# A change to a kernel

A Trainium2 kernel in Tile for eight cores. Each change is traced through the code before it is run; then its result is given, and at the end why.

## The inputs

From the reference program:

~~~python
D_MODEL = 2048
BATCH = 1
SEQ = 512
DEPTH = 1
N_MIXERS = 3
HEAD_DIM = 64
N_HEADS = D_MODEL // HEAD_DIM
N_KV = N_HEADS // 8
GQA_GROUP = N_HEADS // N_KV
Q_DIM = N_HEADS * HEAD_DIM
KV_DIM = N_KV * HEAD_DIM
ATTN_SCALE = HEAD_DIM ** -0.5
BLOCK = 128
SWA_WINDOW = 128
DIL_PATTERNS = ((128, 1), (512, 4), (2048, 16))
N_DIL = len(DIL_PATTERNS)
IDX_HEADS = 16
IDX_DIM = 64
TOPK_MAX = 256
D_FF = 256 * math.ceil(8 * D_MODEL / (3 * 256))
DEEPNORM_ALPHA = (2 * DEPTH) ** 0.25
DEEPNORM_BETA = (8 * DEPTH) ** -0.25
LN_EPS = 1e-5
A_IN = Q_DIM + 2 * KV_DIM
B_IN = N_DIL * (Q_DIM + 2 * KV_DIM)
C_SPLITS = (Q_DIM, Q_DIM + KV_DIM, Q_DIM + 2 * KV_DIM,
            Q_DIM + 2 * KV_DIM + IDX_HEADS * IDX_DIM,
            Q_DIM + 2 * KV_DIM + IDX_HEADS * IDX_DIM + IDX_DIM)
C_IN = C_SPLITS[-1] + IDX_HEADS
kernel_name = 'hybrid_swa_dilated_dsa_deepnorm'
_drawn_inputs = setup_float32
def setup_float32(seed: int = 0) -> dict:
    key = jax.random.key(0)
    ks = jax.random.split(key, 12)
    n_a, n_b, n_c = (_n_layers_of(m) for m in range(N_MIXERS))
    def nrm(k, shape, scale):
        return jax.random.normal(k, shape, jnp.float32) * scale
    out_scale = Q_DIM ** -0.5 * DEEPNORM_BETA
    return {
        'x': nrm(ks[0], (BATCH, SEQ, D_MODEL), 1.0),
        'a_w_in': nrm(ks[1], (n_a, D_MODEL, A_IN), D_MODEL ** -0.5),
        'a_sinks': nrm(ks[2], (n_a, N_HEADS), 0.5),
        'a_w_out': nrm(ks[3], (n_a, Q_DIM, D_MODEL), out_scale),
        'b_w_in': nrm(ks[4], (n_b, D_MODEL, B_IN), D_MODEL ** -0.5),
        'b_w_out': nrm(ks[5], (n_b, Q_DIM, D_MODEL), out_scale),
        'c_w_in': nrm(ks[6], (n_c, D_MODEL, C_IN), D_MODEL ** -0.5),
        'c_w_out': nrm(ks[7], (n_c, Q_DIM, D_MODEL), out_scale),
        'ln_g': 1.0 + nrm(ks[8], (DEPTH, 2, D_MODEL), 0.02),
        'ln_b': nrm(ks[9], (DEPTH, 2, D_MODEL), 0.02),
        'ffn_w_gate_up': nrm(ks[10], (DEPTH, D_MODEL, 2 * D_FF), D_MODEL ** -0.5),
        'ffn_w_down': nrm(ks[11], (DEPTH, D_FF, D_MODEL), D_FF ** -0.5 * DEEPNORM_BETA),
    }
def setup_float32(seed=0):
    import zlib
    import numpy as np
    out = dict(_drawn_inputs(seed))
    spreads = {}
    factors = {'a_sinks': 3.987}
    for name, (base, spread) in spreads.items():
        noise = np.random.default_rng([zlib.crc32(name.encode()), seed]).standard_normal(out[name].shape)
        drawn = base * np.exp(spread * noise) if base else spread * noise
        out[name] = __import__('jax').numpy.asarray(drawn.astype(out[name].dtype))
    for name, factor in factors.items():
        out[name] = (out[name] * factor).astype(out[name].dtype)
    return out
def setup_inputs():
    return {k: jnp.asarray(v).astype(jnp.bfloat16) for k, v in setup_float32(0).items()}
~~~

## The kernel

This version passes the check below.

~~~python
import numpy as np
import concourse.bass as bass
from concourse import mybir
BF = mybir.dt.bfloat16
F32 = mybir.dt.float32
A = mybir.AluOpType
F = mybir.ActivationFunctionType
AX = mybir.AxisListType
ALPHA = float(2.0 ** 0.25)
EPS = 1e-5
D = 2048
KC = 16
NQ = 4
ALL = [list(range(8))]
def input_shard_spec():
    eight = ("core_a", "core_b", "hbm")
    return {
        "a_sinks": (None, eight),
        "a_w_out": (None, None, eight),
        "ffn_w_down": (None, None, eight),
    }
def kernel(tc, ins, outs):
    with tc.manual_schedule():
        _body(tc, ins, outs)
def _body(tc, ins, outs):
    nc = tc.nc
    x, w_in, sinks = ins["x"], ins["a_w_in"], ins["a_sinks"]
    w_out, w_gu, w_dn = ins["a_w_out"], ins["ffn_w_gate_up"], ins["ffn_w_down"]
    ln_g, ln_b = ins["ln_g"], ins["ln_b"]
    out = outs[0]
    slopes_np = (2.0 ** (-8.0 * np.arange(1, 33) / 32)).astype(np.float32).reshape(8, 4)
    slopes_d = nc.inline_tensor(slopes_np, name="alibi_slopes")
    def bs(q):
        return slice(q * 128, (q + 1) * 128)
    def kp(ap):
        return ap.rearrange("(k p) c -> p k c", p=128)
    def after(inst, dep):
        tc.add_manual_dep(inst.ins, dep.ins.name, mybir.DependencyInfo(mybir.DependencyClass.Sync, mybir.DependencyReason.DATA), reason="load order")
    with (
        tc.sbuf_pool(name="w", bufs=1) as wp,
        tc.sbuf_pool(name="c", bufs=1) as cp,
        tc.sbuf_pool(name="t", bufs=2) as tp,
        tc.sbuf_pool(name="cc", bufs=1) as ccp,
        tc.psum_pool(name="ps", bufs=1) as pp,
    ):
        def ps(shape, dt, tag):
            return pp.tile(shape, dt, name="ps_" + tag, tag=tag, bufs={"tr": 2, "sc": 2, "mm": 3, "st": 1}[tag])
        oTa = ccp.tile([128, NQ * 2048], BF, name="oTa")
        oT = [oTa[:, 2048 * q:2048 * q + 2048].rearrange("p (r c f) -> p r c f", r=8, c=2) for q in range(NQ)]
        zT = ccp.tile([128, NQ, KC, 130], BF, name="zT")
        st = ccp.tile([128, 2, 8, 4], F32, name="st")
        hTa = ccp.tile([128, 40, 512], BF, name="hTa")
        hT = [hTa[:, 8 * j:8 * j + 8, :] for j in range(5)]
        x0T = hTa[:, 0:4, :].rearrange("p a (s c) -> p (a s) c", s=4)
        xaT = [None] + [hTa[:, 4 * q:4 * q + 4, :].rearrange("p a (g k t) -> p (a g) k t", g=2, t=16) for q in range(1, NQ)]
        hTt = ccp.tile([128, 8, 256], BF, name="hTt")
        st2 = ccp.tile([128, NQ, 8, 6], F32, name="st2")
        wkv = hTa[:, 36:40, :].rearrange("p a (s c) -> p (a s) c", s=4).rearrange("p (s k) c -> p s k c", k=2)
        yall = [oTa[:, 2048 * t:2048 * t + 2048].rearrange("p (r f) -> p r f", r=8) for t in range(NQ)]
        shared = [oTa[:], zT[:], st[:], hTa[:], hTt[:], st2[:]]
        with tc.collective(replica_groups=ALL, shared_outs=shared, sems=31) as cc:
            sems = list(cc.sems)
            def send(dst, src, pat, kind="repeat"):
                s = sems.pop(0)
                inc = cc.remote_dma_broadcast_einops(dst, src, remote_sem=s, **{kind: pat})
                cc.wait_inc(s, inc, acquire=[dst])
            def ld(o, i, eng=None):
                return (eng or nc.sync).dma_start(out=o, in_=i)
            front_cm = tc.sbuf_pool(name="front", bufs=1)
            fp = front_cm.__enter__()
            wq = fp.tile([128, KC, 256], BF, name="wq")
            wo = fp.tile([128, KC, 256], BF, name="wo")
            wg = wp.tile([128, KC, 640], BF, name="wg")
            wu = wp.tile([128, KC, 640], BF, name="wu")
            wt = wp.tile([128, KC, 256], BF, name="wt")
            wuf = wu[:].rearrange("p k c -> p (k c)")
            kvr = wuf[:, 0:1024].rearrange("p (k c) -> p k c", k=2)
            kvd = wuf[:, 1024:3072].rearrange("p (s k c) -> p s k c", s=8, k=2)
            wtf = wt[:].rearrange("p k c -> p (k c)")
            x0 = wtf[:, 0:2048]
            xo = wtf[0:48, 2048:4096]
            ld(x0, x[0, 0:128, :])
            sp = nc.sync.partition_id()
            ld(kvr, w_in[0, bass.ds(sp * 256, 256), 2048:2560].rearrange("(k p) c -> p k c", p=128))
            ld(xo, x[0, 128:512, :].rearrange("(t r) f -> t r f", r=8)[:, bass.ds(sp, 1), :].rearrange("t r f -> t (r f)"))
            for i in range(4):
                ld(wq[:, 4 * i:4 * i + 4, :], kp(w_in[0, 512 * i:512 * i + 512, bass.ds(sp * 256, 256)]))
            ap_ = nc.scalar.partition_id()
            slope = cp.tile([128, 4], F32, name="slope")
            ld(slope[:], slopes_d[bass.ds(ap_, 1), :].rearrange("a h -> (a h)").partition_broadcast(128), nc.scalar)
            sk_b = cp.tile([128, 4], BF, name="sk_b")
            ld(sk_b[:], sinks[0, :].partition_broadcast(128), nc.scalar)
            warm = cp.tile([128, 512], BF, name="warm")
            nc.vector.memset(warm[:], 0.0)
            ident_b = cp.tile([128, 128], BF, name="ident_b")
            nc.vector.memset(ident_b[:], 0.0)
            nc.gpsimd.affine_select(out=ident_b[:], in_=ident_b[:], compare_op=A.not_equal, fill=1.0, base=0, pattern=[[-1, 128]], channel_multiplier=1)
            ones_b = cp.tile([128, 128], BF, name="ones_b")
            nc.vector.memset(ones_b[:], 1.0)
            mhalf = cp.tile([128, 2], F32, name="mhalf")
            nc.vector.memset(mhalf[:], -0.5)
            dm = cp.tile([128, 256], F32, name="dm")
            nc.gpsimd.iota(dm[:], pattern=[[-1, 256]], base=128, channel_multiplier=1, allow_small_or_imprecise_dtypes=True)
            nc.gpsimd.affine_select(out=dm[:], in_=dm[:], compare_op=A.is_ge, fill=1e30, base=128, pattern=[[-1, 256]], channel_multiplier=1)
            nc.gpsimd.affine_select(out=dm[:], in_=dm[:], compare_op=A.is_ge, fill=1e30, base=-1, pattern=[[1, 256]], channel_multiplier=-1)
            bias = cp.tile([128, 4, 256], F32, name="bias")
            sink = cp.tile([128, 4], F32, name="sink")
            qT = cp.tile([128, 2, 512], BF, name="qT")
            kvT = cp.tile([128, 512], BF, name="kvT")
            kT2 = cp.tile([128, 512], BF, name="kT2")
            v = cp.tile([128, NQ, 64], BF, name="v")
            def xr(q, k):
                return x0T[:, k, :] if q == 0 else xaT[q][:, :, k, :]
            def xo_view(ap, q):
                return ap if q == 0 else ap.rearrange("p (t r) -> p r t", t=16)
            qps, kps, vps, att, pts, ptp, ops, ons, ots, sps = ({} for _ in range(10))
            marks = {}
            HO = [0, 2, 1, 3]
            def qproj0():
                p = [ps([128, 128], F32, "mm") for c in range(2)]
                for k in range(KC):
                    for c in range(2):
                        nc.tensor.matmul(p[c][:], lhsT=wq[:, k, c * 128:(c + 1) * 128], rhs=xr(0, k), start=(k == 0), stop=(k == KC - 1))
                for c in range(2):
                    nc.scalar.activation(out=qT[:, c, bs(0)], in_=p[c][:], func=F.Copy, scale=-0.125)
            def qproj(q, c):
                if c == 0:
                    qps[q] = ps([128, 2, 128], F32, "mm")
                for k in range(KC):
                    nc.tensor.matmul(xo_view(qps[q][:, c, :], q), lhsT=wq[:, k, c * 128:(c + 1) * 128], rhs=xr(q, k), start=(k == 0), stop=(k == KC - 1))
            def q_evac(q):
                nc.scalar.activation(out=qT[:, :, bs(q)], in_=qps[q][:], func=F.Copy, scale=-0.125)
            def kvproj(q):
                p = kps[q] = ps([128, 128], F32, "mm")
                for k in range(KC):
                    nc.tensor.matmul(xo_view(p[:], q), lhsT=wkv[:, k // 2, k % 2, :], rhs=xr(q, k), start=(k == 0), stop=(k == KC - 1))
            def kv_evac(q):
                nc.vector.tensor_copy(kvT[:, bs(q)], kps[q][:])
            def k_dup(q):
                nc.scalar.copy(kT2[64:128, bs(q)], kvT[0:64, bs(q)])
            def vtrans(q):
                vps[q] = ps([128, 64], BF, "st")
                nc.tensor.transpose(vps[q][:], kvT[64:128, bs(q)], ident_b[64:128, 64:128])
            def v_evac(q):
                nc.vector.tensor_copy(v[:, q, :], vps[q][:])
            class Att:
                pass
            def smm(n):
                a = att[n] = Att()
                a.k0 = 0 if n else 1
                a.W = (2 - a.k0) * 128
                ks = slice((n - 1 + a.k0) * 128, (n + 1) * 128)
                a.s = tp.tile([128, 4, 256], F32, name="s_sb")
                a.nm = tp.tile([128, 4], F32, name="nm")
                a.den = tp.tile([128, 4], F32, name="den")
                a.es = tp.tile([128, 4], F32, name="es")
                a.r = tp.tile([128, 4], F32, name="r")
                a.pb = tp.tile([128, 4, 256], BF, name="pb")
                a.ps = [ps([128, 2, 256], F32, "sc") for j in range(2)]
                for h in HO:
                    j = h % 2
                    nc.tensor.matmul(a.ps[j][:, h // 2, 0:a.W], lhsT=qT[64 * j:64 * j + 64, h // 2, bs(n)], rhs=(kT2 if j else kvT)[64 * j:64 * j + 64, ks], start=True, stop=True)
            def smin(n, i):
                a, h = att[n], HO[i]
                nc.vector.tensor_tensor_reduce(out=a.s[:, h, 0:a.W], in0=a.ps[h % 2][:, h // 2, 0:a.W], in1=bias[:, h, a.k0 * 128:256], scale=1.0,
                                               scalar=sink[:, h:h + 1], op0=A.add, op1=A.min, accum_out=a.nm[:, h:h + 1])
            def sexp(n, i):
                a, h = att[n], HO[i]
                nc.scalar.activation(out=a.pb[:, h, 0:a.W], in_=a.s[:, h, 0:a.W], func=F.Exp, scale=-1.0, bias=a.nm[:, h:h + 1], accum_out=a.den[:, h:h + 1])
            def es_sub(n):
                a = att[n]
                nc.vector.tensor_tensor(out=a.es[:], in0=a.nm[:], in1=sink[:], op=A.subtract)
            def es_exp(n):
                a = att[n]
                nc.scalar.activation(out=a.es[:], in_=a.es[:], func=F.Exp)
            def rcp(n):
                a = att[n]
                nc.vector.tensor_tensor(out=a.r[:], in0=a.den[:], in1=a.es[:], op=A.add)
                nc.vector.reciprocal(out=a.r[:], in_=a.r[:])
            def ptrans(n, kb):
                a = att[n]
                p = ptp[n, kb] = ps([128, 4, 128], BF, "tr")
                for h in HO:
                    nc.tensor.transpose(p[:, h, :], a.pb[:, h, (kb - a.k0) * 128:(kb - a.k0 + 1) * 128], ident_b[:])
            def pt_evac(n, kb):
                pts[n, kb] = tp.tile([128, 4, 128], BF, name=f"pt{kb}")
                (nc.scalar.copy if kb else nc.vector.tensor_copy)(pts[n, kb][:], ptp[n, kb][:])
            def pv(n):
                k0 = att[n].k0
                p = ops[n] = ps([128, 4, 64], F32, "st")
                for h in range(4):
                    for kb in range(k0, 2):
                        nc.tensor.matmul(p[:, h, :], lhsT=pts[n, kb][:, h, :], rhs=v[:, n - 1 + kb, :], start=(kb == k0), stop=(kb == 1))
            def o_norm(n):
                ons[n] = tp.tile([128, 4, 64], BF, name="on")
                nc.vector.tensor_tensor(out=ons[n][:], in0=ops[n][:], in1=att[n].r[:].unsqueeze(2).to_broadcast([128, 4, 64]), op=A.mult)
            def otrans(n):
                ots[n] = ps([128, 2, 128], BF, "st")
                for c in range(2):
                    nc.tensor.transpose(ots[n][:, c, :], ons[n][:, 2 * c:2 * c + 2, :].rearrange("p h d -> p (h d)"), ident_b[:])
            oos = {}
            def o_evac(n):
                oos[n] = tp.tile([128, 2, 128], BF, name="oo")
                marks["oo", n] = nc.scalar.copy(oos[n][:], ots[n][:])
            def o_send(n):
                send(oT[n], oos[n][:], "R p c f -> S p R c f")
            vpid = nc.vector.partition_id()
            bc = cp.tile([128, NQ, 2, 128], F32, name="bc")
            ax1 = cp.tile([128, NQ, 2, 128], BF, name="ax1")
            zk = [cp.tile([128, 2, 128], BF, name=f"zk{q}") for q in range(NQ)]
            gbc = cp.tile([128, 36], F32, name="gbc")
            gba = cp.tile([128, 4], F32, name="gba")
            ops_ = {}
            def outproj(q, c):
                if c == 0:
                    ops_[q] = ps([128, 2, 128], F32, "mm")
                p = ops_[q]
                if True:
                    for k in range(KC):
                        nc.tensor.matmul(p[:, c, :], lhsT=wo[:, k, c * 128:(c + 1) * 128], rhs=oT[q][:, k // 2, k % 2, :], start=(k == 0), stop=(k == KC - 1))
            z2s = {}
            zgs = {}
            sos = {}
            def zpost(q):
                p = ops_[q]
                z = zk[q]
                if q == 0:
                    nc.vector.scalar_tensor_tensor(out=z[:], in0=x0T[:, bass.ds(vpid * 2, 2), :], scalar=ALPHA, in1=p[:], op0=A.mult, op1=A.add)
                else:
                    for c in range(2):
                        nc.vector.scalar_tensor_tensor(out=z[:, c, :].rearrange("p (t r) -> p r t", t=16), in0=xaT[q][:, :, bass.ds(vpid * 2 + c, 1), :].rearrange("p r k t -> p r (k t)"),
                                                       scalar=ALPHA, in1=p[:, c, :].rearrange("p (t r) -> p r t", t=16), op0=A.mult, op1=A.add)
                zg = tp.tile([128, 2, 128], BF, name="zg")
                for c in range(2):
                    marks["z", q] = nc.vector.tensor_scalar(out=zg[:, c, :], in0=z[:, c, :], scalar1=gbc[:, 32 + c:33 + c], scalar2=None, op0=A.mult)
                zgs[q] = zg
            def z_send(q):
                send(zT[:, q, :, 0:128].rearrange("p (r c) f -> p r c f", c=2), zgs[q][:], "R p c f -> S p R c f")
            def z_square(q):
                z = zk[q]
                z2s[q] = tp.tile([128, 2, 128], BF, name="z2")
                if q < 2:
                    nc.gpsimd.tensor_tensor(out=z2s[q][:], in0=z[:], in1=z[:], op=A.mult)
                else:
                    nc.scalar.activation(out=z2s[q][:], in_=z[:], func=F.Square)
            def stats(q):
                z, z2 = zk[q], z2s[q]
                sp_ = sps[q] = ps([128, 2], F32, "sc" if q < 2 else "mm")
                for c in range(2):
                    nc.tensor.matmul(sp_[:, 0:1], lhsT=z[:, c, :], rhs=ones_b[:, 0:1], start=(c == 0), stop=(c == 1))
                for c in range(2):
                    nc.tensor.matmul(sp_[:, 1:2], lhsT=z2[:, c, :], rhs=ones_b[:, 0:1], start=(c == 0), stop=(c == 1))
            def s_evac(q):
                if q % 2 == 0:
                    sos[q // 2] = tp.tile([128, 4], F32, name="so")
                marks["s", q] = nc.vector.tensor_copy(sos[q // 2][:, 2 * (q % 2):2 * (q % 2) + 2], sps[q][:])
            def s_send(q):
                send(st[:, q // 2], sos[q // 2][:], "R p f -> S p R f")
            dgs = {}
            def ln1(q):
                mv = tp.tile([128, 2, 2], F32, name="mv")
                nc.vector.tensor_reduce(out=mv[:], in_=st[:, q // 2].rearrange("p r (q f) -> p q f r", f=2), axis=AX.X, op=A.add)
                nc.vector.tensor_scalar(out=mv[:], in0=mv[:], scalar1=1.0 / D, scalar2=None, op0=A.mult)
                t = tp.tile([128, 2], F32, name="t1")
                nc.vector.tensor_tensor(out=t[:], in0=mv[:, :, 0], in1=mv[:, :, 0], op=A.mult)
                rs = tp.tile([128, 2], F32, name="rs1")
                nc.vector.scalar_tensor_tensor(out=rs[:], in0=mv[:, :, 1], scalar=EPS, in1=t[:], op0=A.add, op1=A.subtract)
                nc.gpsimd.tensor_tensor(out=mv[:, :, 1], in0=rs[:], in1=mhalf[:], op=A.pow)
                hi = tp.tile([128, 2, 2], BF, name="hi")
                nc.vector.tensor_copy(hi[:], mv[:])
                lo = tp.tile([128, 2, 2], F32, name="lo")
                nc.vector.tensor_tensor(out=lo[:], in0=mv[:], in1=hi[:], op=A.subtract)
                hif = tp.tile([128, 2, 2], F32, name="hif")
                nc.vector.tensor_copy(hif[:], hi[:])
                for qq in range(2):
                    dg = tp.tile([128, 2, 2, 128], BF, name="dg")
                    for a, src in enumerate((hif, lo)):
                        for i in range(2):
                            nc.vector.tensor_scalar(out=dg[:, a, i, :], in0=ident_b[:], scalar1=src[:, qq, i:i + 1], scalar2=None, op0=A.mult)
                    dgs[q + qq] = dg
            def ln1_bc(q0):
                for q in (q0, q0 + 1):
                    dg = dgs[q]
                    p = ps([128, 2, 128], F32, "tr")
                    for a in range(2):
                        nc.tensor.matmul(p[:], lhsT=ones_b[:], rhs=dg[:, a], start=(a == 0), stop=(a == 1))
                    nc.scalar.copy(bc[:, q], p[:])
            def resid(q):
                for c in range(2):
                    t2 = tp.tile([128, 128], F32, name="t2")
                    nc.gpsimd.tensor_tensor(out=t2[:], in0=zk[q][:, c, :], in1=bc[:, q, 0, :], op=A.subtract)
                    nc.gpsimd.tensor_tensor(out=t2[:], in0=t2[:], in1=bc[:, q, 1, :], op=A.mult)
                    nc.gpsimd.tensor_scalar(out=ax1[:, q, c, :], in0=t2[:], scalar1=gba[:, c:c + 1], scalar2=gba[:, 2 + c:3 + c], op0=A.mult, op1=A.add)
            csb = cp.tile([128, 12, 2], F32, name="csb")
            csrc = {}
            ups = {}
            def up(w, j, i, hf, tag, qs=(0, 1)):
                if 0 in qs:
                    ups[j, i, hf] = ps([128, 258], F32, tag)
                p = ups[j, i, hf]
                n0 = 130 if hf == 0 else 128
                for qq in qs:
                    q = hf * 2 + qq
                    N = 130 if q == 0 else 128
                    o0 = n0 if qq else 0
                    for k in range(KC):
                        nc.tensor.matmul(p[:, o0:o0 + N], lhsT=w[:, k, j * 128:(j + 1) * 128], rhs=zT[:, q, k, 0:N], start=(k == 0), stop=(k == KC - 1))
                if hf == 0:
                    csrc[2 * j + i] = p
                    return bass.AP(tensor=p[:].tensor, offset=p[:].offset, ap=[p[:].ap[0], [130, 2], [1, 128]])
                return p[:, 0:256].rearrange("p (q t) -> p q t", t=128)
            def evac(j, pg, pu, mu, rstd, hout):
                vals = []
                for i, ps_ in ((0, pg), (1, pu)):
                    p = csrc.pop(2 * j + i, None)
                    if p is not None:
                        nc.vector.tensor_scalar(out=csb[:, 2 * j + i, 0:1], in0=p[:, 128:129], scalar1=-1.0, scalar2=None, op0=A.mult)
                        nc.vector.tensor_copy(csb[:, 2 * j + i, 1:2], p[:, 129:130])
                    a = tp.tile([128, 256], F32, name=f"ev{i}")
                    av = a[:].rearrange("p (q t) -> p q t", t=128)
                    nc.vector.scalar_tensor_tensor(out=av, in0=mu, scalar=csb[:, 2 * j + i, 0:1], in1=ps_, op0=A.mult, op1=A.add)
                    nc.vector.tensor_tensor(out=av, in0=av, in1=rstd, op=A.mult)
                    vals.append(a)
                sg = tp.tile([128, 256], F32, name="sg")
                nc.scalar.activation(out=sg[:], in_=vals[0][:], func=F.Silu, bias=csb[:, 2 * j, 1:2])
                return nc.vector.scalar_tensor_tensor(out=hout, in0=vals[1][:], scalar=csb[:, 2 * j + 1, 1:2], in1=sg[:], op0=A.add, op1=A.mult)
            hjs = {}
            def evac_own(j, hf, pg, pu):
                if hf == 0:
                    hjs[j] = tp.tile([128, 512], BF, name="hj", bufs=3)
                marks["h", j] = evac(j, pg, pu, bc[:, 2 * hf:2 * hf + 2, 0, :], bc[:, 2 * hf:2 * hf + 2, 1, :], hjs[j][:, hf * 256:(hf + 1) * 256])
                if hf == 1:
                    send(hT[j], hjs[j][:], "R p f -> S p R f")
            def warmup(n):
                p = ps([128, 512], F32, "mm")
                for i in range(n):
                    nc.tensor.matmul(p[:], lhsT=warm[:, 0:128], rhs=warm[:], start=True, stop=True)
            warmup(6)
            for hf in range(2):
                p = ps([128, 8, 128], BF, "tr")
                for k in range(8):
                    kk = hf * 8 + k
                    nc.tensor.transpose(p[:, k, :], x0[:, kk * 128:(kk + 1) * 128], ident_b[:])
                if hf == 0:
                    nc.vector.tensor_copy(x0T[:, 0:8, :], p[:])
                else:
                    nc.scalar.copy(x0T[:, 8:16, :], p[:])
            for kk in range(2):
                for part in range(2):
                    o = kvd[:, :, kk, part * 64:part * 64 + 64].rearrange("p (g b) c -> p g b c", b=2)
                    i = kvr[:, kk, part * 256:part * 256 + 256].rearrange("p (g c) -> p g c", g=4).unsqueeze(2).to_broadcast([128, 4, 2, 64])
                    marks["kv"] = nc.vector.tensor_copy(o, i)
            send(wkv, kvd, "R p S k c -> S p R k c", kind="rearrange")
            xow = cp.tile([128, 3, 16, 16], BF, name="xow")
            p = ps([128, 16, 64], BF, "st")
            for k in range(16):
                nc.tensor.transpose(p[:, k, 0:48], xo[:, k * 128:(k + 1) * 128], ident_b[0:48, 0:48])
            for q in range(1, NQ):
                (nc.scalar.copy if q == 3 else nc.vector.tensor_copy)(xow[:, q - 1], p[:, :, 16 * q - 16:16 * q])
            xsend = lambda q: send(xaT[q].rearrange("p r k t -> p r (k t)"), xow[:, q - 1].rearrange("p k t -> p (k t)"), "R p f -> S p R f")
            xsend(1)
            xsend(2)
            xsend(3)
            nc.vector.tensor_scalar(out=sink[:], in0=sk_b[:], scalar1=-1.0, scalar2=None, op0=A.mult)
            for h in range(4):
                nc.vector.tensor_scalar(out=bias[:, h, :], in0=dm[:], scalar1=slope[:, h:h + 1], scalar2=None, op0=A.mult)
            gbr = cp.tile([36, 128], BF, name="gbr")
            ld(gbr[0:16, :], ln_g[0, 0, :].rearrange("(k p) -> k p", p=128))
            ld(gbr[16:32, :], ln_b[0, 0, :].rearrange("(k p) -> k p", p=128))
            ld(gbr[32:34, :], ln_g[0, 0, bass.ds(sp * 256, 256)].rearrange("(k p) -> k p", p=128))
            ld(gbr[34:36, :], ln_b[0, 0, bass.ds(sp * 256, 256)].rearrange("(k p) -> k p", p=128))
            for i in range(2):
                l = ld(wo[:, 8 * i:8 * i + 8, :], kp(w_out[0, 1024 * i:1024 * i + 1024, :]))
                after(l, marks["kv"])
            ld(wg[:, :, 0:256], kp(w_gu[0, :, bass.ds(sp * 640, 256)]))
            def load_wu(i, dep):
                after(ld(wu[:, 8 * i:8 * i + 8, 0:256], kp(w_gu[0, 1024 * i:1024 * i + 1024, bass.ds(sp * 640 + 5632, 256)])), dep)
            warmup(5)
            gbp = []
            def gb_trans():
                gbp.append(ps([128, 36], BF, "st"))
                nc.tensor.transpose(gbp[0][:], gbr[:], ident_b[0:36, 0:36])
            def gb_evac():
                nc.vector.tensor_copy(gbc[:], gbp[0][:])
                nc.vector.tensor_scalar(out=gba[:], in0=gbc[:, 32:36], scalar1=ALPHA, scalar2=None, op0=A.mult)
                nc.vector.tensor_copy(zT[:, 0, :, 128:130], gbc[:, 0:32].rearrange("p (t k) -> p k t", t=2))
            qproj0()
            kvproj(0)
            kv_evac(0)
            qproj(1, 0)
            k_dup(0)
            smm(0)
            vtrans(0)
            qproj(1, 1)
            smin(0, 0)
            smin(0, 1)
            sexp(0, 0)
            v_evac(0)
            smin(0, 2)
            sexp(0, 1)
            smin(0, 3)
            kvproj(1)
            sexp(0, 2)
            es_sub(0)
            sexp(0, 3)
            es_exp(0)
            q_evac(1)
            ptrans(0, 1)
            kv_evac(1)
            kvproj(2)
            rcp(0)
            pt_evac(0, 1)
            k_dup(1)
            vtrans(1)
            smm(1)
            v_evac(1)
            kv_evac(2)
            qproj(3, 0)
            smin(1, 0)
            k_dup(2)
            smin(1, 1)
            sexp(1, 0)
            smin(1, 2)
            kvproj(3)
            sexp(1, 1)
            smin(1, 3)
            sexp(1, 2)
            es_sub(1)
            sexp(1, 3)
            pv(0)
            kv_evac(3)
            qproj(3, 1)
            o_norm(0)
            k_dup(3)
            es_exp(1)
            rcp(1)
            ptrans(1, 0)
            q_evac(3)
            ptrans(1, 1)
            pt_evac(1, 0)
            vtrans(3)
            smm(3)
            pt_evac(1, 1)
            v_evac(3)
            otrans(0)
            qproj(2, 0)
            smin(3, 0)
            o_evac(0)
            load_wu(0, marks["oo", 0])
            smin(3, 1)
            o_send(0)
            sexp(3, 0)
            smin(3, 2)
            sexp(3, 1)
            pv(1)
            smin(3, 3)
            qproj(2, 1)
            sexp(3, 2)
            o_norm(1)
            sexp(3, 3)
            es_sub(3)
            es_exp(3)
            otrans(1)
            q_evac(2)
            ptrans(3, 0)
            rcp(3)
            o_evac(1)
            load_wu(1, marks["oo", 1])
            ptrans(3, 1)
            pt_evac(3, 0)
            smm(2)
            o_send(1)
            pt_evac(3, 1)
            gb_trans()
            outproj(0, 0)
            smin(2, 0)
            gb_evac()
            sexp(2, 0)
            smin(2, 1)
            vtrans(2)
            outproj(0, 1)
            v_evac(2)
            sexp(2, 1)
            smin(2, 2)
            smin(2, 3)
            sexp(2, 2)
            pv(3)
            zpost(0)
            sexp(2, 3)
            outproj(1, 0)
            o_norm(3)
            z_send(0)
            z_square(0)
            es_sub(2)
            ptrans(2, 0)
            es_exp(2)
            rcp(2)
            ptrans(2, 1)
            otrans(3)
            pt_evac(2, 0)
            stats(0)
            pt_evac(2, 1)
            outproj(1, 1)
            s_evac(0)
            o_evac(3)
            o_send(3)
            pv(2)
            zpost(1)
            up(wu, 0, 1, 0, "sc", [0])
            o_norm(2)
            z_send(1)
            z_square(1)
            otrans(2)
            up(wg, 0, 0, 0, "mm", [0])
            o_evac(2)
            o_send(2)
            stats(1)
            outproj(3, 0)
            s_evac(1)
            s_send(1)
            ln1(0)
            u0 = up(wu, 0, 1, 0, "sc", [1])
            outproj(2, 0)
            outproj(3, 1)
            outproj(2, 1)
            zpost(3)
            z_square(3)
            z_send(3)
            g0 = up(wg, 0, 0, 0, "mm", [1])
            zpost(2)
            z_square(2)
            z_send(2)
            ln1_bc(0)
            evac_own(0, 0, g0, u0)
            g1 = up(wg, 1, 0, 0, "st")
            for q in (2, 3):
                stats(q)
                s_evac(q)
            s_send(3)
            u1 = up(wu, 1, 1, 0, "sc")
            ln1(2)
            evac_own(1, 0, g1, u1)
            for w, o in ((wg, 0), (wu, 5632)):
                for kh in range(2):
                    l = ld(w[:, 8 * kh:8 * kh + 8, 256:640], kp(w_gu[0, 1024 * kh:1024 * kh + 1024, bass.ds(sp * 640 + (o + 256), 384)]))
                    after(l, marks["s", 3])
            for i in range(2):
                ld(wt[:, :, 128 * i:128 * i + 128], kp(w_gu[0, :, bass.ds((sp // 2) * 128 + (5120 + 5632 * i), 128)]))
            g2 = cp.tile([128, 256], BF, name="g2")
            ld(g2[:], ln_g[0, 1, bass.ds(sp * 256, 256)].partition_broadcast(128))
            b2 = cp.tile([128, 256], BF, name="b2")
            ld(b2[:], ln_b[0, 1, bass.ds(sp * 256, 256)].partition_broadcast(128))
            for j in range(2):
                g = up(wg, j, 0, 1, "mm")
                u = up(wu, j, 1, 1, "sc")
                if j == 0:
                    ln1_bc(2)
                evac_own(j, 1, g, u)
                if j == 0:
                    thalf = ap_ % 2
                    zh0 = oTa[:, 0:KC * 130].rearrange("p (k f) -> p k f", k=KC)
                    zh = [zh0[:, :, 0:128], oTa[:, KC * 130:KC * 258].rearrange("p (k f) -> p k f", k=KC)]
                    nc.scalar.copy(zh0[:, :, 128:130], zT[:, 0, :, 128:130])
                    for qq in range(2):
                        nc.scalar.copy(zh[qq], zT[:, bass.ds(thalf * 2 + qq, 1), :, 0:128].rearrange("p q k f -> p (q k) f"))
            front_cm.__exit__(None, None, None)
            with tc.sbuf_pool(name="back", bufs=1, reuse_waits="tile") as bp:
                wd = bp.tile([128, 44, 256], BF, name="wd")
                for i in range(4):
                    l = ld(wd[:, i * 11:(i + 1) * 11, :], kp(w_dn[0, i * 1408:(i + 1) * 1408, :]))
                    after(l, marks["h", 1])
                resid(0)
                resid(1)
                def own(j):
                    for hf in range(2):
                        tag = "mm" if hf == 0 else "sc"
                        g = up(wg, j, 0, hf, tag)
                        u = up(wu, j, 1, hf, tag)
                        evac_own(j, hf, g, u)
                own(2)
                resid(2)
                resid(3)
                ht = tp.tile([128, 256], BF, name="ht")
                vhalf = vpid % 2
                pss = []
                for i in range(2):
                    p = ps([128, 258], F32, "mm")
                    for k in range(KC):
                        nc.tensor.matmul(p[:, 0:130], lhsT=wt[:, k, i * 128:(i + 1) * 128], rhs=zh0[:, k, :], start=(k == 0), stop=(k == KC - 1))
                    for k in range(KC):
                        nc.tensor.matmul(p[:, 130:258], lhsT=wt[:, k, i * 128:(i + 1) * 128], rhs=zh[1][:, k, :], start=(k == 0), stop=(k == KC - 1))
                    nc.vector.tensor_scalar(out=csb[:, 10 + i, 0:1], in0=p[:, 128:129], scalar1=-1.0, scalar2=None, op0=A.mult)
                    nc.vector.tensor_copy(csb[:, 10 + i, 1:2], p[:, 129:130])
                    pss.append(bass.AP(tensor=p[:].tensor, offset=p[:].offset, ap=[p[:].ap[0], [130, 2], [1, 128]]))
                evac(5, pss[0], pss[1], bc[:, bass.ds(vhalf * 2, 2), 0, :], bc[:, bass.ds(vhalf * 2, 2), 1, :], ht[:])
                send(hTt[:], ht[:], "R p f -> S p R f")
                own(3)
                own(4)
                epst = cp.tile([128, 1], F32, name="epst")
                nc.vector.memset(epst[:], EPS)
                nc.scalar.activation(out=epst[0:1, :], in_=epst[0:1, :], func=F.Sqrt)
                nc.vector.memset(epst[:], EPS)
                dps = {}
                def down(t, js, first, last):
                    if first:
                        dps[t] = ps([128, 256], F32, "tr" if t < 2 else "mm")
                    p = dps[t]
                    mms = []
                    for j in js:
                        if j == 5:
                            mms += [(hTt[:, 2 * i + t // 2, (t % 2) * 128:(t % 2) * 128 + 128], wd[:, 40 + i, :], p[:]) for i in range(4)]
                            mms += [(ax1[:, t, c, :], ident_b[:], p[:, c * 128:(c + 1) * 128]) for c in range(2)]
                        else:
                            mms += [(hT[j][:, r, bs(t)], wd[:, 5 * r + j, :], p[:]) for r in range(8)]
                    for i, (l_, r_, o_) in enumerate(mms):
                        nc.tensor.matmul(o_, lhsT=l_, rhs=r_, start=(first and i == 0), stop=(last and i == len(mms) - 1), skip_group_check=True)
                fin = {}
                def fin1(t):
                    s6 = tp.tile([128, 6], F32, name="s6")
                    nc.vector.bn_stats(out=s6[:], in_=dps[t][:])
                    send(st2[:, t], s6[:], "R p f -> S p R f")
                def fin2(t):
                    p = dps[t]
                    mv = tp.tile([128, 2], F32, name="mv2")
                    nc.vector.bn_aggr(out=mv[:], in_=st2[:, t].rearrange("p r f -> p (r f)"))
                    sd = tp.tile([128, 1], F32, name="sd")
                    nc.scalar.activation(out=sd[:], in_=mv[:, 1:2], func=F.Sqrt, bias=epst[:])
                    y1 = tp.tile([128, 256], F32, name="y1")
                    nc.vector.scalar_tensor_tensor(out=y1[:], in0=p[:], scalar=mv[:, 0:1], in1=g2[:], op0=A.subtract, op1=A.mult)
                    nc.vector.reciprocal(out=sd[:], in_=sd[:])
                    y2 = tp.tile([128, 256], BF, name="y2")
                    nc.vector.scalar_tensor_tensor(out=y2[:], in0=y1[:], scalar=sd[:], in1=b2[:], op0=A.mult, op1=A.add)
                    n = 32 if t == 3 else 128
                    for a in range(128 // n):
                        rows = slice(n * a, n * a + n)
                        send(yall[t][rows], y2[rows, :], "R p f -> S p R f")
                        nc.sync.dma_start(out=out[0, t * 128 + rows.start:t * 128 + rows.stop, :], in_=yall[t][rows].rearrange("p r f -> p (r f)"))
                early = [0, 1, 2, 5, 3]
                down(0, early, True, False)
                down(1, early, True, False)
                down(0, [4], False, True)
                fin1(0)
                down(1, [4], False, True)
                fin1(1)
                fin2(0)
                down(2, early + [4], True, True)
                fin2(1)
                fin1(2)
                fin2(2)
                down(3, early + [4], True, True)
                fin1(3)
                fin2(3)
~~~

## The check

Each version is built for the chip and then run in the instruction-level simulator with its race detector on. The run must end, and the outputs must be finite and agree with the reference within bounds. A version can fail by a data race, a semaphore race, a deadlock, NaN or inf, wrong values, a read of memory that it has not written, or a refusal by the build. The simulator fills memory that was never written with NaN and refuses most reads of bytes that still belong to an earlier tile. Tile gives a tile its slot at its first write; tiles of one tag take their slots in the order in which the code first writes them, while other ready work may be reordered; a deadlock over slots is found when the kernel is built.

## Change 1, to the kernel above

~~~diff
--- before.py
+++ after.py
@@ -56,6 +56,7 @@
         hTt = ccp.tile([128, 8, 256], BF, name="hTt")
         st2 = ccp.tile([128, NQ, 8, 6], F32, name="st2")
         wkv = hTa[:, 36:40, :].rearrange("p a (s c) -> p (a s) c", s=4).rearrange("p (s k) c -> p s k c", k=2)
+        kvx = [hTa[:, 32 + q, :].rearrange("p (r f) -> p r f", r=8) for q in range(NQ)]
         yall = [oTa[:, 2048 * t:2048 * t + 2048].rearrange("p (r f) -> p r f", r=8) for t in range(NQ)]
         shared = [oTa[:], zT[:], st[:], hTa[:], hTt[:], st2[:]]
         with tc.collective(replica_groups=ALL, shared_outs=shared, sems=31) as cc:
@@ -64,8 +65,13 @@
                 s = sems.pop(0)
                 inc = cc.remote_dma_broadcast_einops(dst, src, remote_sem=s, **{kind: pat})
                 cc.wait_inc(s, inc, acquire=[dst])
+            hsem, hinc, hacq = sems.pop(0), [0], []
+            def hsend(dst, src):
+                hinc[0] += cc.remote_dma_broadcast_einops(dst, src, remote_sem=hsem, repeat="R p f -> S p R f")
+                hacq.append(dst)
             def ld(o, i, eng=None):
                 return (eng or nc.sync).dma_start(out=o, in_=i)
+            tpid = nc.tensor.partition_id()
             front_cm = tc.sbuf_pool(name="front", bufs=1)
             fp = front_cm.__enter__()
             wq = fp.tile([128, KC, 256], BF, name="wq")
@@ -86,6 +92,7 @@
             for i in range(4):
                 ld(wq[:, 4 * i:4 * i + 4, :], kp(w_in[0, 512 * i:512 * i + 512, bass.ds(sp * 256, 256)]))
             ap_ = nc.scalar.partition_id()
+            vpid = nc.vector.partition_id()
             slope = cp.tile([128, 4], F32, name="slope")
             ld(slope[:], slopes_d[bass.ds(ap_, 1), :].rearrange("a h -> (a h)").partition_broadcast(128), nc.scalar)
             sk_b = cp.tile([128, 4], BF, name="sk_b")
@@ -130,14 +137,27 @@
                     nc.tensor.matmul(xo_view(qps[q][:, c, :], q), lhsT=wq[:, k, c * 128:(c + 1) * 128], rhs=xr(q, k), start=(k == 0), stop=(k == KC - 1))
             def q_evac(q):
                 nc.scalar.activation(out=qT[:, :, bs(q)], in_=qps[q][:], func=F.Copy, scale=-0.125)
+            kvh = {}
+            half = tpid % 2
+            vpair = vpid // 2
+            apair = ap_ // 2
             def kvproj(q):
-                p = kps[q] = ps([128, 128], F32, "mm")
+                p = kps[q] = ps([128, 64], F32, "mm")
                 for k in range(KC):
-                    nc.tensor.matmul(xo_view(p[:], q), lhsT=wkv[:, k // 2, k % 2, :], rhs=xr(q, k), start=(k == 0), stop=(k == KC - 1))
+                    if q == 0:
+                        o, r = p[:], x0T[:, k, bass.ds(half * 64, 64)]
+                    else:
+                        o, r = p[:].rearrange("p (t r) -> p r t", t=8), xaT[q][:, :, k, bass.ds(half * 8, 8)]
+                    nc.tensor.matmul(o, lhsT=wkv[:, k // 2, k % 2, :], rhs=r, start=(k == 0), stop=(k == KC - 1))
+            def kv_half(q):
+                kvh[q] = tp.tile([128, 64], BF, name="kvh", bufs=4)
+                marks["kvh", q] = nc.vector.tensor_copy(kvh[q][:], kps[q][:])
+            def kv_send(q):
+                send(kvx[q], kvh[q][:], "R p f -> S p R f")
             def kv_evac(q):
-                nc.vector.tensor_copy(kvT[:, bs(q)], kps[q][:])
+                nc.vector.tensor_copy(kvT[:, bs(q)].rearrange("p (r f) -> p r f", r=2), kvx[q][:, bass.ds(vpair * 2, 2), :])
             def k_dup(q):
-                nc.scalar.copy(kT2[64:128, bs(q)], kvT[0:64, bs(q)])
+                nc.scalar.copy(kT2[64:128, bs(q)].rearrange("p (r f) -> p r f", r=2), kvx[q][0:64, bass.ds(apair * 2, 2), :])
             def vtrans(q):
                 vps[q] = ps([128, 64], BF, "st")
                 nc.tensor.transpose(vps[q][:], kvT[64:128, bs(q)], ident_b[64:128, 64:128])
@@ -162,7 +182,7 @@
                     nc.tensor.matmul(a.ps[j][:, h // 2, 0:a.W], lhsT=qT[64 * j:64 * j + 64, h // 2, bs(n)], rhs=(kT2 if j else kvT)[64 * j:64 * j + 64, ks], start=True, stop=True)
             def smin(n, i):
                 a, h = att[n], HO[i]
-                nc.vector.tensor_tensor_reduce(out=a.s[:, h, 0:a.W], in0=a.ps[h % 2][:, h // 2, 0:a.W], in1=bias[:, h, a.k0 * 128:256], scale=1.0,
+                marks["min", n, i] = nc.vector.tensor_tensor_reduce(out=a.s[:, h, 0:a.W], in0=a.ps[h % 2][:, h // 2, 0:a.W], in1=bias[:, h, a.k0 * 128:256], scale=1.0,
                                                scalar=sink[:, h:h + 1], op0=A.add, op1=A.min, accum_out=a.nm[:, h:h + 1])
             def sexp(n, i):
                 a, h = att[n], HO[i]
@@ -176,7 +196,7 @@
             def rcp(n):
                 a = att[n]
                 nc.vector.tensor_tensor(out=a.r[:], in0=a.den[:], in1=a.es[:], op=A.add)
-                nc.vector.reciprocal(out=a.r[:], in_=a.r[:])
+                marks["rcp", n] = nc.vector.reciprocal(out=a.r[:], in_=a.r[:])
             def ptrans(n, kb):
                 a = att[n]
                 p = ptp[n, kb] = ps([128, 4, 128], BF, "tr")
@@ -204,7 +224,6 @@
                 marks["oo", n] = nc.scalar.copy(oos[n][:], ots[n][:])
             def o_send(n):
                 send(oT[n], oos[n][:], "R p c f -> S p R c f")
-            vpid = nc.vector.partition_id()
             bc = cp.tile([128, NQ, 2, 128], F32, name="bc")
             ax1 = cp.tile([128, NQ, 2, 128], BF, name="ax1")
             zk = [cp.tile([128, 2, 128], BF, name=f"zk{q}") for q in range(NQ)]
@@ -330,7 +349,10 @@
                     hjs[j] = tp.tile([128, 512], BF, name="hj", bufs=3)
                 marks["h", j] = evac(j, pg, pu, bc[:, 2 * hf:2 * hf + 2, 0, :], bc[:, 2 * hf:2 * hf + 2, 1, :], hjs[j][:, hf * 256:(hf + 1) * 256])
                 if hf == 1:
-                    send(hT[j], hjs[j][:], "R p f -> S p R f")
+                    if j < 4:
+                        hsend(hT[j], hjs[j][:])
+                    else:
+                        send(hT[j], hjs[j][:], "R p f -> S p R f")
             def warmup(n):
                 p = ps([128, 512], F32, "mm")
                 for i in range(n):
@@ -359,8 +381,6 @@
                 (nc.scalar.copy if q == 3 else nc.vector.tensor_copy)(xow[:, q - 1], p[:, :, 16 * q - 16:16 * q])
             xsend = lambda q: send(xaT[q].rearrange("p r k t -> p r (k t)"), xow[:, q - 1].rearrange("p k t -> p (k t)"), "R p f -> S p R f")
             xsend(1)
-            xsend(2)
-            xsend(3)
             nc.vector.tensor_scalar(out=sink[:], in0=sk_b[:], scalar1=-1.0, scalar2=None, op0=A.mult)
             for h in range(4):
                 nc.vector.tensor_scalar(out=bias[:, h, :], in0=dm[:], scalar1=slope[:, h:h + 1], scalar2=None, op0=A.mult)
@@ -369,12 +389,12 @@
             ld(gbr[16:32, :], ln_b[0, 0, :].rearrange("(k p) -> k p", p=128))
             ld(gbr[32:34, :], ln_g[0, 0, bass.ds(sp * 256, 256)].rearrange("(k p) -> k p", p=128))
             ld(gbr[34:36, :], ln_b[0, 0, bass.ds(sp * 256, 256)].rearrange("(k p) -> k p", p=128))
-            for i in range(2):
-                l = ld(wo[:, 8 * i:8 * i + 8, :], kp(w_out[0, 1024 * i:1024 * i + 1024, :]))
-                after(l, marks["kv"])
-            ld(wg[:, :, 0:256], kp(w_gu[0, :, bass.ds(sp * 640, 256)]))
+            def load_wo(i, dep):
+                after(ld(wo[:, 4 * i:4 * i + 4, :], kp(w_out[0, 512 * i:512 * i + 512, :])), dep)
+            def load_wg(i, dep):
+                after(ld(wg[:, 4 * i:4 * i + 4, 0:256], kp(w_gu[0, 512 * i:512 * i + 512, bass.ds(sp * 640, 256)])), dep)
             def load_wu(i, dep):
-                after(ld(wu[:, 8 * i:8 * i + 8, 0:256], kp(w_gu[0, 1024 * i:1024 * i + 1024, bass.ds(sp * 640 + 5632, 256)])), dep)
+                after(ld(wu[:, 4 * i:4 * i + 4, 0:256], kp(w_gu[0, 512 * i:512 * i + 512, bass.ds(sp * 640 + 5632, 256)])), dep)
             warmup(5)
             gbp = []
             def gb_trans():
@@ -386,150 +406,170 @@
                 nc.vector.tensor_copy(zT[:, 0, :, 128:130], gbc[:, 0:32].rearrange("p (t k) -> p k t", t=2))
             qproj0()
             kvproj(0)
+            kv_half(0)
+            load_wo(0, marks["kvh", 0])
+            kv_send(0)
+            kvproj(1)
+            xsend(2)
+            qproj(1, 0)
+            kv_half(1)
+            kv_send(1)
             kv_evac(0)
-            qproj(1, 0)
             k_dup(0)
+            gb_trans()
             smm(0)
-            vtrans(0)
+            gb_evac()
             qproj(1, 1)
             smin(0, 0)
+            load_wo(1, marks["min", 0, 0])
             smin(0, 1)
             sexp(0, 0)
+            smin(0, 2)
+            kvproj(2)
+            q_evac(1)
+            smin(0, 3)
+            sexp(0, 1)
+            vtrans(0)
+            xsend(3)
+            kv_evac(1)
+            qproj(2, 0)
+            k_dup(1)
+            kv_half(2)
+            load_wo(2, marks["kvh", 2])
+            sexp(0, 2)
             v_evac(0)
-            smin(0, 2)
-            sexp(0, 1)
-            smin(0, 3)
-            kvproj(1)
-            sexp(0, 2)
             es_sub(0)
+            kv_send(2)
+            es_exp(0)
             sexp(0, 3)
-            es_exp(0)
-            q_evac(1)
-            ptrans(0, 1)
-            kv_evac(1)
-            kvproj(2)
-            rcp(0)
-            pt_evac(0, 1)
-            k_dup(1)
             vtrans(1)
             smm(1)
-            v_evac(1)
-            kv_evac(2)
-            qproj(3, 0)
+            rcp(0)
+            load_wo(3, marks["rcp", 0])
+            ptrans(0, 1)
             smin(1, 0)
-            k_dup(2)
+            load_wg(0, marks["min", 1, 0])
+            qproj(2, 1)
+            pt_evac(0, 1)
             smin(1, 1)
             sexp(1, 0)
             smin(1, 2)
+            load_wg(1, marks["min", 1, 2])
             kvproj(3)
             sexp(1, 1)
+            v_evac(1)
             smin(1, 3)
             sexp(1, 2)
+            pv(0)
+            kv_evac(2)
+            qproj(3, 0)
             es_sub(1)
+            kv_half(3)
+            load_wg(2, marks["kvh", 3])
+            q_evac(2)
+            o_norm(0)
+            kv_send(3)
+            es_exp(1)
             sexp(1, 3)
-            pv(0)
-            kv_evac(3)
-            qproj(3, 1)
-            o_norm(0)
-            k_dup(3)
-            es_exp(1)
+            k_dup(2)
+            otrans(0)
             rcp(1)
             ptrans(1, 0)
+            o_evac(0)
+            load_wg(3, marks["oo", 0])
+            load_wu(0, marks["oo", 0])
+            smm(2)
+            pt_evac(1, 0)
+            o_send(0)
+            vtrans(2)
+            k_dup(3)
+            ptrans(1, 1)
+            smin(2, 0)
+            qproj(3, 1)
+            pt_evac(1, 1)
+            v_evac(2)
+            smin(2, 1)
+            sexp(2, 0)
+            smin(2, 2)
+            pv(1)
+            smin(2, 3)
             q_evac(3)
-            ptrans(1, 1)
-            pt_evac(1, 0)
-            vtrans(3)
+            sexp(2, 2)
+            o_norm(1)
             smm(3)
-            pt_evac(1, 1)
-            v_evac(3)
-            otrans(0)
-            qproj(2, 0)
+            kv_evac(3)
+            sexp(2, 3)
+            otrans(1)
+            outproj(0, 0)
             smin(3, 0)
-            o_evac(0)
-            load_wu(0, marks["oo", 0])
+            o_evac(1)
+            load_wu(1, marks["oo", 1])
+            load_wu(2, marks["oo", 1])
             smin(3, 1)
-            o_send(0)
-            sexp(3, 0)
+            sexp(2, 1)
+            o_send(1)
             smin(3, 2)
             sexp(3, 1)
-            pv(1)
+            vtrans(3)
+            ptrans(2, 0)
             smin(3, 3)
-            qproj(2, 1)
             sexp(3, 2)
-            o_norm(1)
+            ptrans(2, 1)
+            v_evac(3)
+            outproj(0, 1)
+            es_sub(3)
+            pt_evac(2, 0)
+            pt_evac(2, 1)
+            es_sub(2)
+            es_exp(2)
+            es_exp(3)
+            sexp(3, 0)
+            rcp(2)
+            pv(2)
+            zpost(0)
+            load_wu(3, marks["z", 0])
             sexp(3, 3)
-            es_sub(3)
-            es_exp(3)
-            otrans(1)
-            q_evac(2)
+            outproj(1, 0)
+            o_norm(2)
+            z_send(0)
+            z_square(0)
+            rcp(3)
             ptrans(3, 0)
-            rcp(3)
-            o_evac(1)
-            load_wu(1, marks["oo", 1])
+            otrans(2)
             ptrans(3, 1)
             pt_evac(3, 0)
-            smm(2)
-            o_send(1)
+            o_evac(2)
+            outproj(1, 1)
             pt_evac(3, 1)
-            gb_trans()
-            outproj(0, 0)
-            smin(2, 0)
-            gb_evac()
-            sexp(2, 0)
-            smin(2, 1)
-            vtrans(2)
-            outproj(0, 1)
-            v_evac(2)
-            sexp(2, 1)
-            smin(2, 2)
-            smin(2, 3)
-            sexp(2, 2)
+            o_send(2)
             pv(3)
-            zpost(0)
-            sexp(2, 3)
-            outproj(1, 0)
+            zpost(1)
+            stats(0)
+            up(wg, 0, 0, 0, "mm", [0])
+            s_evac(0)
             o_norm(3)
-            z_send(0)
-            z_square(0)
-            es_sub(2)
-            ptrans(2, 0)
-            es_exp(2)
-            rcp(2)
-            ptrans(2, 1)
+            z_send(1)
+            z_square(1)
             otrans(3)
-            pt_evac(2, 0)
-            stats(0)
-            pt_evac(2, 1)
-            outproj(1, 1)
-            s_evac(0)
+            up(wu, 0, 1, 0, "sc", [0])
             o_evac(3)
             o_send(3)
-            pv(2)
-            zpost(1)
-            up(wu, 0, 1, 0, "sc", [0])
-            o_norm(2)
-            z_send(1)
-            z_square(1)
-            otrans(2)
-            up(wg, 0, 0, 0, "mm", [0])
-            o_evac(2)
-            o_send(2)
+            outproj(2, 0)
             stats(1)
-            outproj(3, 0)
+            outproj(2, 1)
             s_evac(1)
             s_send(1)
             ln1(0)
             u0 = up(wu, 0, 1, 0, "sc", [1])
-            outproj(2, 0)
+            zpost(2)
+            z_square(2)
+            outproj(3, 0)
+            z_send(2)
+            g0 = up(wg, 0, 0, 0, "mm", [1])
             outproj(3, 1)
-            outproj(2, 1)
             zpost(3)
             z_square(3)
             z_send(3)
-            g0 = up(wg, 0, 0, 0, "mm", [1])
-            zpost(2)
-            z_square(2)
-            z_send(2)
             ln1_bc(0)
             evac_own(0, 0, g0, u0)
             g1 = up(wg, 1, 0, 0, "st")
@@ -593,8 +633,9 @@
                     nc.vector.tensor_copy(csb[:, 10 + i, 1:2], p[:, 129:130])
                     pss.append(bass.AP(tensor=p[:].tensor, offset=p[:].offset, ap=[p[:].ap[0], [130, 2], [1, 128]]))
                 evac(5, pss[0], pss[1], bc[:, bass.ds(vhalf * 2, 2), 0, :], bc[:, bass.ds(vhalf * 2, 2), 1, :], ht[:])
-                send(hTt[:], ht[:], "R p f -> S p R f")
+                hsend(hTt[:], ht[:])
                 own(3)
+                cc.wait_inc(hsem, hinc[0], acquire=hacq)
                 own(4)
                 epst = cp.tile([128, 1], F32, name="epst")
                 nc.vector.memset(epst[:], EPS)
~~~

### Trace

1. The diff, hunk by hunk.
   - `kvx`: four views, `hTa[:, 32..35, :]`, each [128, 8, 64].
   - `hsem`/`hsend`: one semaphore for several broadcasts, destinations collected in `hacq`; `tpid` on TensorE.
   - `vpid` moves up beside `ap_`.
   - `kvproj` now makes 64 columns ("mm"), `kv_half` and `kv_send` are new, and `kv_evac` and `k_dup` read `kvx`.
   - `smin` and `rcp` record marks; the old `vpid` line goes.
   - `evac_own` uses `hsend` for j < 4.
   - `xsend(2)` and `xsend(3)` move into the schedule.
   - `load_wo`, `load_wg` and `load_wu` become quarter loads behind marks.
   - The attention and projection schedule is rewritten.
   - `hTt` goes through `hsend`, followed by one `wait_inc(hsem, ...)` after `own(3)`.

2. Does `sems=31` still suffice? Old count: wkv 1, x 3, o 4, z 4, s 2, h 5, hTt 1, st2 4, y 3 + 4 = 31. New: kv adds 4, and five sends (hT[0..3], hTt) become one semaphore, removing 4. That gives 31 pops, so the list is exactly used up.

3. Can the shared `hsem` wait pass early? `hinc[0]` is read after `own(3)`. By then hsend has run for j = 0, 1 (the loop), j = 2, hTt and j = 3, which is all five. The only wait asks for the full sum, so no subset of increments satisfies it, and `hacq` lists all five destinations. The first reader, `down(0, early, ...)`, comes later. j = 4 keeps its own semaphore.

4. Do the remote writes into `hTa` overtake readers? `kvx` occupies rows 32-35, `wkv` rows 36-39, x0T and xaT rows 0-15. hT[4] covers rows 32-39. Its send follows ln1 statistics from every core, and each core's statistics follow its `zpost`, which follow its attention and so its reads of `kvx` and `wkv`. hT[0] and hT[1] over x0T/xaT need bc for tokens 256-511, which needs every core's `zpost(2)` and `zpost(3)`. Both are ordered by data.

5. Is the halved K/V indexed correctly? Core r uses KV head r // 2. For q = 0 the half is columns `half * 64` to +64. For q > 0 the position is t * 8 + r; `bass.ds(half * 8, 8)` takes t = 8 * half .. 8 * half + 7, and `"p (t r) -> p r t", t=8` places it at t' * 8 + r, so the global position is 64 * half + t' * 8 + r. `kvx[q][:, bass.ds(vpair * 2, 2), :]` takes cores 2g and 2g + 1, so halves 0 and 1 in order: [128, 2, 64] onto `kvT[:, bs(q)]` split r = 2. `k_dup` moves partitions 0-63 to 64-127 with ScalarE, from SBUF to SBUF, shapes [64, 2, 64] both sides. Each register belongs to the engine that uses it: tpid on TensorE, vpid on VectorE, ap_ on ScalarE.

6. Are the weight quarters complete before their readers? wo 0, 1, 2, 3 hang on kvh0, min(0,0), kvh2, rcp(0), all before `outproj(0, 0)`. wg 0-3 hang on min(1,0), min(1,2), kvh3, oo0, before `up(wg, 0, 0, 0, "mm", [0])`. wu 0, 1, 2, 3 hang on oo0, oo1, oo1, z0, before `up(wu, 0, 1, 0, "sc", [0])`. Each mark is set above its use.

7. PSUM slots. "mm" (3) first writes up to ops3: warm, warm, p0, p1, k0, k1, q1, k2, q2, k3, q3, ops0, ops1, wg, ops2, ops3. For k2 the release of k0 is enough: `kv_half(0)` stands above. For k3 that of q1 is enough: `q_evac(1)` stands above `kvproj(3)`. For q3 that of k2 is enough: `kv_half(2)` above. For ops0 that of q2 is enough, for ops1 k3, for wg q3, for ops2 `zpost(0)`, for ops3 `zpost(1)`; all precede. "st" (1): gb_trans/gb_evac, then vtrans(0)/v_evac(0), vtrans(1)/v_evac(1), pv(0)/o_norm(0), otrans(0)/o_evac(0), vtrans(2)/v_evac(2), pv(1) and so on, always released first. "sc" (2): `smm(3)` comes after `smin(2, 3)`, so both banks are free. "tr" (2): `ptrans(3, 0)` follows `pt_evac(2, 0)`. No slot cycle shows.

8. Reads before writes in the new schedule: for each n, `smm(n)` needs `q_evac(n)`, `kv_evac(n)`, `k_dup(n)`.
   - n = 0: `kv_evac(0)`, `k_dup(0)`, then `smm(0)`; the q copy is inside `qproj0`.
   - n = 1: `q_evac(1)`, `kv_evac(1)`, `k_dup(1)`, then `smm(1)`.
   - n = 2: `kv_evac(2)`, `q_evac(2)`, `k_dup(2)`, then `smm(2)`.
   - n = 3: `k_dup(3)` and `q_evac(3)` precede, but the lines run `o_norm(1)`, `smm(3)`, `kv_evac(3)`, `sexp(2, 3)`.

9. Is there an earlier `kv_evac(3)`? The old call, between `pv(0)` and `qproj(3, 1)`, is removed by the diff. After `kv_send(3)` come es_exp(1), sexp(1,3), k_dup(2), otrans(0), and so on; none is `kv_evac(3)`. The only call sits right after `smm(3)`.

10. What does `smm(3)` read? `ks = slice((3 - 1 + 0) * 128, 4 * 128)` = 256:512. For h = 0 and h = 2, j = 0, so rhs is `(kT2 if j else kvT)[0:64, 256:512]`. Columns 384:512 of `kvT` are written only by `kv_evac(3)`; `kv_evac(0..2)` write 0:384. `kvT` is its own tile in pool `cp` and nothing else fills it. For j = 1 rhs is kT2, whose block 3 `k_dup(3)` wrote. So the first matmul of `smm(3)` (h = 0) reads 128 columns never written.

11. Could dependency tracking repair that? The matmul precedes the write in code order, so the tracked edge is write-after-read: `kv_evac(3)` waits for the matmul. This orders the pair the wrong way on every schedule. It is therefore no race, but a certain read of unwritten bytes.

12. Remaining places. `vtrans(3)` follows `kv_evac(3)`. `rcp(2)` follows all four `sexp(2, *)`, and `rcp(3)` all four `sexp(3, *)`. `es_sub(3)` before `es_sub(2)` uses two slots already released by `rcp(0)` and `rcp(1)`. `xsend(2)` and `xsend(3)` precede `kvproj(2)` and `kvproj(3)`.

13. Weighing: semaphores, slots, half indexing and loads close. The one fault is the swapped pair `smm(3)`, `kv_evac(3)`, met on every core with any timing. The scores for heads 0 and 2 of block 3 would take NaN from unwritten `kvT`; the read itself comes first. The forecast is a failure by a read of memory never written.

Verdict before the run: it reads memory that it has not written, or goes out of bounds (chance of passing: 3 in 100).

### Result

The version read memory that it had not written, or went out of bounds.

~~~text
concourse.bass_interp.WorkerFailure: Worker process crashed during simulation: 1 (exit code 1), 2 (exit code 1), 3 (exit code 1), 4 (exit code 1), 5 (exit code 1), 6 (exit code 1), 7 (exit code 1), 8 (exit code 1)
Worker 1 raised RuntimeError: Attempt to read data for sbuf tensor kvT_169 (id: 27) accessed memory that's partially uninitialized
(The other workers' errors are in this exception's `raised`, and on stderr.)
~~~

## Trying a fix

Steps 8 to 11 found this fault: the tile `kvT_169` that all eight workers report as partially uninitialized is `kvT`, whose columns 384:512 `smm(3)` reads one line above `kv_evac(3)`. The repair has to write that block before `smm(3)`.

~~~diff
--- before.py
+++ after.py
@@ -497,6 +497,6 @@
             sexp(2, 2)
             o_norm(1)
+            kv_evac(3)
             smm(3)
-            kv_evac(3)
             sexp(2, 3)
             otrans(1)
~~~

With the lines exchanged, `smm(3)` waits for the copy that fills columns 384:512, and all other operands of blocks 0 to 3 are already written above their readers. `kv_send(3)` stands well above, so the copy's remote wait closes no cycle, and `o_norm(1)` stays ahead of it on VectorE. No tile or semaphore is added: 31 pops remain. The remaining risk is a hidden fault in the shared `hsem` count or the reused rows of `hTa`. Chance of passing: 87 in 100.

The patched version passed the check.

The run confirms the exchange cures the fault: `smm(3)` now waits for the copy into columns 384:512. It gives up only the freedom to start `smm(3)` before that copy, and no part of the change. The try says "all eight workers report", but the printed text gives the uninitialized-tensor error for Worker 1 alone; of the others it prints exit codes. The patched version was not run on a chip.

## Why change 1 failed

Tracked dependencies follow program order: a read written above its producer makes the producer wait, never the read. The first kernel was protected because its `kv_evac(3)`, after `pv(0)`, stood ahead of `smm(3)`.

A chip would be harmed too, though this was not run. The code orders the matmul before the copy, so heads 0 and 2 of the last block would use whatever those bytes held.

The trace in hindsight. The forecast was right. Steps 8 to 10 decided it, and step 11 rightly made it certain rather than a race. The recount agrees: 31 semaphores, five sends on `hsem`, the "mm" first writes with three slots, and the rcp and sexp order. The patched version passed with semaphores, half indexing and the shared `hsem` wait unchanged, which also supports the closings in steps 2 to 5.

To carry over. When a hand-ordered schedule is reshuffled, list for each block the copies that feed its matmul and check that every one stands above it; when a copy that read another copy's result is made independent of it, as `k_dup` is here (it read `kvT` and now reads `kvx`), check each separately, because the one no longer shows that the other has run.
